# A change to a kernel

A Trainium2 kernel in Tile. Each change is traced through the code before it is run; then its result is given, and at the end why.

## The inputs

From the reference program:

~~~python
D_MODEL = 2048
BATCH = 1
SEQ = 512
DEPTH = 1
N_META = 16
SB_HEADS = 8
SB_HEAD_DIM = D_MODEL // 16
SB_WIDTH = SB_HEADS * SB_HEAD_DIM
POOL_WINDOWS = (2, 4, 8, 16)
POOL_GROUPS = len(POOL_WINDOWS)
POOL_WIDTH = D_MODEL // 2
POOL_GROUP_DIM = POOL_WIDTH // POOL_GROUPS
Q_BLOCK = 128
RMS_EPS = 1e-6
IN_SIZES = (SB_WIDTH, SB_WIDTH, SB_WIDTH, SB_WIDTH, POOL_WIDTH, POOL_WIDTH, D_MODEL, D_MODEL)
IN_COLS = sum(IN_SIZES)
DEPTH_2 = 2
MIX_WIDTH = D_MODEL
EPS = 1e-6
BLOCK = 128
NEG = -1e30
SWA_WIDTH = MIX_WIDTH // 2
SWA_HEAD_DIM = 64
SWA_Q_HEADS = SWA_WIDTH // SWA_HEAD_DIM
SWA_KV_HEADS = 2
SWA_GROUP = SWA_Q_HEADS // SWA_KV_HEADS
WINDOW = 128
MLA_WIDTH = MIX_WIDTH - SWA_WIDTH
MLA_V_DIM = 128
MLA_HEADS = MLA_WIDTH // MLA_V_DIM
MLA_NOPE_DIM = 128
MLA_ROPE_DIM = 64
MLA_QK_DIM = MLA_NOPE_DIM + MLA_ROPE_DIM
Q_LORA_RANK = 384
KV_LORA_RANK = 256
ROPE_THETA = 10000.0
A_Q = SWA_Q_HEADS * SWA_HEAD_DIM
A_KV = SWA_KV_HEADS * SWA_HEAD_DIM
A_GATE = SWA_WIDTH
def setup_inputs(seed=0):
    out = dict(first_inputs(seed))
    for name, value in second_inputs(seed + 1).items():
        if name != "x":
            out[name + "_2"] = value
    return out
def setup_inputs(seed=0):
    import zlib
    import numpy as np
    out = dict(_drawn_inputs(seed))
    spreads = {}
    factors = {'meta_tokens': 2.995,
     'norm_gain': 5.166,
     'attn_norm_g_2': 7.321,
     'swa_sinks_2': 29.784,
     'q_a_norm_g_2': 8.0,
     'kv_a_norm_g_2': 8.0,
     'final_norm_g_2': 8.096}
    for name, (base, spread) in spreads.items():
        noise = np.random.default_rng([zlib.crc32(name.encode()), seed]).standard_normal(out[name].shape)
        drawn = base * np.exp(spread * noise) if base else spread * noise
        out[name] = __import__('jax').numpy.asarray(drawn.astype(out[name].dtype))
    for name, factor in factors.items():
        out[name] = (out[name] * factor).astype(out[name].dtype)
    return out
~~~

## The kernel

This version passes the check below. Parts that the changes do not touch are left out, as marked.

~~~python
import numpy as np
import concourse.bass as bass
import concourse.tile as tile
from concourse import mybir
F32 = mybir.dt.float32
F32R = mybir.dt.float32r
AF = mybir.ActivationFunctionType
ALU = mybir.AluOpType
AX = mybir.AxisListType
PSUM = bass.MemoryType.PSUM
DRAM = bass.MemoryType.DRAM
P = 128
D = 2048
KT = D // P
S = 512
META = 16
NT = S + META
EPS = 1e-6
UW = NT
CH = 1024
STAGE_BUFS = 3
H_BUFS = 3
L_BUFS = 3
AHEAD = 2
U_BUFS = 74
SIDE_BANKS = 5
STEP = 2500
C_ID, C_TRI, C_MASK, C_D, C_COS, C_SIN, C_END = 0, 128, 256, 384, 1152, 1664, 2176
V_NG, V_FG, V_G0, V_G1, V_FG2, V_PS, V_QA, V_KV, V_SK, V_END = 0, 16, 32, 48, 64, 80, 88, 94, 98, 130
ZC0 = [0, 112, 240, 368, 496]
ZW = [512, 400, 272, 144, 16]
ZN = [128, 128, 128, 128, 16]
def mmcost(n):
    return max(108.0, 216.0 * n / 512)
class Unit:
    def __init__(self, chunks, body):
        self.chunks = chunks
        self.body = body
class K:
    def __init__(self, nc, tc, ins, out):
        self.nc, self.tc, self.i, self.out = nc, tc, ins, out
        self.clock = 0.0
        self.gens = []
        self.side_live = 0
        self.hold = None
        self.held = []
    def U(self, name, dt=F32):
        return self.up.tile([P, UW], dt, tag="u", name=name)
    def UR(self, name):
        return self.U(name, F32R)
    def small(self, name):
        return self.smp.tile([P, 4], F32, tag="sm", name=name)
    def bank(self, name):
        return self.pp.tile([P, 512], F32, tag="b", name=name)
    def side_bank(self, name):
        self.side_live += 1
        return self.bank(name)
    def done(self, n=1):
        self.side_live -= n
    def start(self, gen, ready=0.0):
        g = [gen, self.clock + ready, 0, False]
        self.gens.append(g)
        return g
    def advance(self, g):
        try:
            cost, delay, need = next(g[0])
            self.clock += cost
            g[1] = self.clock + delay
            g[2] = need
        except StopIteration:
            g[3] = True
            self.gens.remove(g)
    def poll(self):
        for g in list(self.gens):
            if g[1] <= self.clock and self.side_live + g[2] <= SIDE_BANKS:
                self.advance(g)
        if self.held and self.hold[3]:
            self.release()
    def need(self, *gs):
        for g in gs:
            while not g[3]:
                if self.side_live + g[2] > SIDE_BANKS:
                    others = [x for x in self.gens if x is not g]
                    self.advance(others[0])
                else:
                    self.advance(g)
    def run(self, plan):
        self.chunks = [c for u in plan if isinstance(u, Unit) for c in u.chunks]
        self.ci = self.si = self.di = 0
        self.staged, self.split_w = {}, {}
        for u in plan:
            if isinstance(u, Unit):
                for cost in u.body():
                    self.clock += cost
                    self.poll()
            else:
                u()
    def fetch(self, n):
        while self.di < min(n, len(self.chunks), self.si + STAGE_BUFS):
            ap = self.chunks[self.di]
            half = isinstance(ap, tuple)
            ap = ap[0] if half else ap
            w = ap.shape[-1]
            t = self.wp.tile([P, CH], F32, tag="ws", bufs=STAGE_BUFS, name="ws")
            cuts = [0, 256, w] if self.di == 0 else [0, w]
            for a, b in zip(cuts, cuts[1:]):
                self.nc.sync.dma_start(t[:, a:b], ap[:, a:b])
            self.staged[self.di] = (t, w, half)
            self.di += 1
    def ahead(self, n):
        n = min(n, len(self.chunks))
        while self.si < n:
            self.fetch(self.si + 1)
            t, w, half = self.staged.pop(self.si)
            h = self.wp.tile([P, CH], F32R, tag="wh", bufs=H_BUFS, name="wh")
            if half:
                h3 = h.rearrange("p (k c) -> p k c", c=P)
                t3 = t[:, :w].rearrange("p (k c) -> p k c", c=64)
                self.nc.scalar.copy(h3[:, :, :64], t3)
                self.nc.vector.tensor_tensor(h3[:, :, 64:], t3, h3[:, :, :64].bitcast(F32), ALU.subtract)
                self.split_w[self.si] = (h, None)
                self.si += 1
                continue
            l = self.wp.tile([P, CH], F32R, tag="wl", bufs=L_BUFS, name="wl")
            cuts = [0, 256, w] if self.si == 0 else [0, w]
            for a, b in zip(cuts, cuts[1:]):
                self.nc.scalar.copy(h[:, a:b], t[:, a:b])
                self.nc.vector.tensor_tensor(l[:, a:b], t[:, a:b], h[:, a:b].bitcast(F32), ALU.subtract)
                if self.si == 0 and a == 0:
                    self.first()
            self.split_w[self.si] = (h, l)
            self.si += 1
    def chunk(self):
        self.ahead(self.ci + 1 + AHEAD)
        self.fetch(len(self.chunks))
        w = self.split_w.pop(self.ci)
        self.ci += 1
        return w
    def mm3(self, out, a, b, start, stop, skip=False):
        (ah, al), (bh, bl) = a, b
        mm = self.nc.tensor.matmul
        mm(out, ah, bh, start=start, stop=False, skip_group_check=skip)
        mm(out, ah, bl, start=False, stop=False, skip_group_check=skip)
        mm(out, al, bh, start=False, stop=stop, skip_group_check=skip)
    def low(self, l, src, h, eng=None):
        (eng or self.nc.vector).tensor_tensor(l, src, h.bitcast(F32), ALU.subtract)
    def split(self, h, l, src, eng=None):
        self.nc.scalar.copy(h, src)
        self.low(l, src, h, eng)
    def gemm(self, chunk, kts, rhs, outs, first, last, off=0, m=P, stride=None):
        st = stride or m
        wh, wl = chunk
        for n, kt in enumerate(kts):
            sl = slice(off + n * st, off + n * st + m)
            xh, xl = rhs[kt]
            a, z = first and n == 0, last and n == len(kts) - 1
            mm = self.nc.tensor.matmul
            for w, x, s, e in ((wh, xh, a, False), (wh, xl, False, False), (wl, xh, False, z)):
                for ps, lo, hi in outs:
                    mm(ps, w[:, sl], x[:, lo:hi], start=s, stop=e)
            if n % 2 == 1 or n == len(kts) - 1:
                yield (2 if n % 2 else 1) * 3 * sum(mmcost(hi - lo) for _, lo, hi in outs)
    def evacuate(self, f, b):
        if self.hold is not None and not self.hold[3]:
            self.held.append((f, b))
            if sum(len(x) if isinstance(x, list) else 1 for _, x in self.held) >= 6:
                self.release()
        else:
            f(b)
    def release(self):
        self.need(self.hold)
        self.hold = None
        for f, b in self.held:
            f(b)
        self.held.clear()
    def unit(self, src, rhs, evac, ntok=S, lo=0, kts=None, pre=None):
        nk = src.shape[-1] // P
        kts = kts or list(range(nk))
        chunks = [src[:, c:min(c + CH, nk * P)] for c in range(0, nk * P, CH)]
        def body():
            if pre:
                pre()
            if ntok <= 512:
                b = self.bank("pm")
                outs = [(b[:, :ntok], lo, lo + ntok)]
            else:
                h = ntok // 2
                b = [self.bank("pm"), self.bank("pm2")]
                outs = [(b[0][:, :h], lo, lo + h), (b[1][:, :h], lo + h, lo + ntok)]
            for c in range(len(chunks)):
                w = self.chunk()
                yield from self.gemm(w, kts[c * 8:c * 8 + 8], rhs, outs, c == 0, c == len(chunks) - 1)
            self.evacuate(evac, b)
        return Unit(chunks, body)
    def pair_unit(self, srcs, rhs, evacs, lo=0):
        chunks = [s[:, c * CH:c * CH + CH] for c in range(2) for s in srcs]
        def body():
            bs = [self.bank("pm") for _ in srcs]
            for c in range(2):
                for n, b in enumerate(bs):
                    w = self.chunk()
                    yield from self.gemm(w, list(range(c * 8, c * 8 + 8)), rhs, [(b[:, :S], lo, lo + S)], c == 0, c == 1)
                    if c == 1:
                        self.evacuate(evacs[n], b)
        return Unit(chunks, body)
    def rsqrt(self, ms, out, n, cost=0):
        nc = self.nc
        y = self.U("rsy")
        t = self.U("rst")
        nc.scalar.activation(y[:, :n], ms[:, :n], AF.Ln)
        nc.scalar.activation(y[:, :n], y[:, :n], AF.Exp, scale=-0.5)
        yield cost, 2500, 0
        nc.vector.tensor_tensor(t[:, :n], y[:, :n], y[:, :n], ALU.mult)
        nc.vector.scalar_tensor_tensor(t[:, :n], t[:, :n], -0.5, ms[:, :n], ALU.mult, ALU.mult)
        nc.vector.scalar_tensor_tensor(out[:, :n], t[:, :n], 1.5, y[:, :n], ALU.add, ALU.mult)
    def colsum(self, accs, n, name, ones=None):
        accs = accs if isinstance(accs, list) else [accs]
        pcs = [(0, n)] if n <= 512 else [(0, n // 2), (n // 2, n)]
        r = []
        for a, b in pcs:
            ps = self.side_bank(name)
            for x, acc in enumerate(accs):
                self.nc.tensor.matmul(ps[:, :b - a], self.ones if ones is None else ones, acc[:, a:b], start=x == 0, stop=x == len(accs) - 1)
            r.append((ps, a, b))
        return r
    def rms_gen(self, acc, n, nfeat, out, delay=8000, fast=False):
        ones = None
        if not fast:
            yield 0, delay, 0
            acc, ones = self.halves(acc, n), self.trir[:, P:]
            delay = 2500
        yield 0, delay, 2
        ms = self.U("ms")
        for ps, a, b in self.colsum(acc, n, "pms", ones):
            sc = 1.0 / nfeat if fast else -1.0 / nfeat
            self.nc.vector.tensor_scalar(ms[:, a:b], ps[:, :b - a], sc, EPS, ALU.mult, ALU.add)
            self.done()
        yield from self.rsqrt(ms, out, n, (4 if fast else 2) * mmcost(n))
    def halves(self, acc, n):
        h, l = self.UR("ach"), self.UR("acl")
        self.split(h[:, :n], l[:, :n], acc[:, :n])
        return [h, l]
    def addto(self, acc, src, n, first):
        if first:
            self.nc.gpsimd.tensor_copy(acc[:, :n], src[:, :n])
        else:
            self.nc.gpsimd.tensor_tensor(acc[:, :n], acc[:, :n], src[:, :n], ALU.add)
    def sigmoid_of(self, p, n=S):
        nc = self.nc
        e = self.U("sg")
        nc.vector.tensor_scalar(e[:, :n], p, -80.0, None, ALU.max)
        nc.scalar.activation(e[:, :n], e[:, :n], AF.Exp, scale=-1.0)
        nc.scalar.activation(e[:, :n], e[:, :n], AF.Ln, bias=1.0)
        nc.scalar.activation(e[:, :n], e[:, :n], AF.Exp, scale=-1.0)
        return e
    def build(self):
        nc, tc, i = self.nc, self.tc, self.i
        with tc.tile_pool(name="cst", bufs=1) as cp, tc.tile_pool(name="wp", bufs=1, reuse_waits="tile") as self.wp, \
                tc.tile_pool(name="up", bufs=U_BUFS, reuse_waits="tile") as self.up, \
                tc.tile_pool(name="smp", bufs=16, reuse_waits="tile") as self.smp, \
                tc.tile_pool(name="pp", bufs=8, space=PSUM, reuse_waits="tile") as self.pp, \
                tc.tile_pool(name="dp", bufs=1, space=DRAM) as self.dp, tc.manual_schedule():
            nc.scalar.preload_act_table_set("natural_log_exp_and_others")
            self.vec = cp.tile([P, V_END], F32, name="vec")
            self.cst = cp.tile([P, C_END], F32, name="cst")
# ... lines 266 to 269 left out
            self.ones = cp.tile([P, P], F32, name="ones")
            nc.vector.memset(self.ones, 1.0)
            self.trir = cp.tile([P, 2 * P], F32R, name="trir")
            self.rsb = cp.tile([P, NT], F32, name="rsb")
            self.rsq = cp.tile([P, S], F32, name="rsq")
            self.rs1 = cp.tile([P, S], F32, name="rs1")
            self.v4 = [cp.tile([16, 2, P], F32R, name=f"v4_{n}") for n in range(2)]
            self.xs = [self.dp.tile([KT, P, S], F32, name=f"xs{n}") for n in range(2)]
# ... lines 278 to 281 left out
            self.run(plan)
    def vcol(self, base, n):
        return self.vec[:, base + n:base + n + 1]
    def block1(self, plan):
# ... lines 286 to 288 left out
        def load():
            acc = [self.U("acc0"), self.U("acc1")]
            xts = []
            for kt in range(KT):
                if kt in (1, 8, 12):
                    self.fetch((1, 8, 12).index(kt) + 1)
# ... lines 295 to 299 left out
            def scale_x():
                kt = len(self.X)
                xt = xts[kt]
                h, l = self.UR("xh"), self.UR("xl")
                g = self.vcol(V_NG, kt)
                nc.scalar.activation(h, xt, AF.Copy, scale=g)
                nc.vector.scalar_tensor_tensor(l, xt, g, h.bitcast(F32), ALU.mult, ALU.subtract)
                self.X.append((h, l))
            self.first = scale_x
            for n in range(3):
                self.ahead(n + 1)
                while len(self.X) < (8, 12, KT)[n]:
                    scale_x()
            def sums():
                nc.sync.dma_start(self.cst, i["cst"])
                for kt in range(KT):
                    sq = self.U("sq")
                    nc.scalar.activation(sq, xts[kt], AF.Square)
                    a, e = acc[kt % 2], (nc.gpsimd, nc.vector)[kt % 2]
                    if kt < 2:
                        e.tensor_copy(a, sq)
                    else:
                        e.tensor_tensor(a, a, sq, ALU.add)
                    if kt % 2:
                        yield 0, 1000, 0
                nc.scalar.copy(self.trir[:, :P], self.cst[:, C_TRI:C_TRI + P])
                nc.vector.tensor_scalar(self.trir[:, P:], self.ones, -1.0, None, ALU.mult)
                yield from self.rms_gen(acc, NT, D, self.rsb, 5000, True)
                nc.vector.tensor_scalar(self.rsq, self.rsb[:, META:], P ** -0.5, None, ALU.mult)
            self.hold = self.start(sums(), 15000)
        X = self.X
        hd = [dict() for _ in range(8)]
        self.oa = []
        def wt(n):
            return i["w_in"][n]
        def ev_gate(d, key):
            def f(b):
                p, gs = self.U("p"), self.U("gs")
                nc.vector.tensor_tensor(p[:, :S], b, self.rsb[:, META:], ALU.mult)
                e = self.sigmoid_of(p[:, :S])
                nc.gpsimd.tensor_tensor(gs[:, :S], p[:, :S], e[:, :S], ALU.mult)
                d[key] = gs
            return f
        def ev_q(d):
            def f(b):
                q, h, l = self.U("q"), self.UR("qh"), self.UR("ql")
                nc.vector.tensor_tensor(q[:, :S], b, self.rsq, ALU.mult)
                self.split(h[:, :S], l[:, :S], q[:, :S])
                d["q"] = (h, l)
            return f
        def full(b, name):
            t = self.U(name)
            h = NT // 2
            for n in range(2):
                nc.vector.tensor_tensor(t[:, n * h:n * h + h], b[n][:, :h], self.rsb[:, n * h:n * h + h], ALU.mult)
            return t
        def ev_k(d):
            def f(b):
                t, h, l = full(b, "k"), self.UR("kh"), self.UR("kl")
                self.split(h, l, t, nc.gpsimd)
                d["k"] = (h, l)
                self.start(self.stick(d))
            return f
        def ev_v(d):
            def f(b):
                d["v"] = full(b, "v")
            return f
        plan.append(load)
        for h in range(8):
            d = hd[h]
            d["n"] = h
            if h:
                plan.append(self.unit(wt(24 + h), X, ev_gate(d, "gs"), lo=META))
                plan.append(self.unit(wt(h), X, ev_q(d), lo=META))
            else:
                plan.append(self.pair_unit([wt(24), wt(0)], X, [ev_gate(d, "gs"), ev_q(d)], lo=META))
            plan.append(self.unit(wt(16 + h), X, ev_v(d), ntok=NT))
            plan.append(self.unit(wt(8 + h), X, ev_k(d), ntok=NT))
        merged = [None] * KT
        sm = {}
        def ev_m(n):
            def f(b):
                p = self.U("p")
                nc.vector.tensor_tensor(p[:, :S], b, self.rsb[:, META:], ALU.mult)
                sm[n] = self.sigmoid_of(p[:, :S])
            return f
        def ev_ya(n):
            def f(b):
                merged[n] = self.U("mg")
                nc.vector.tensor_tensor(merged[n][:, :S], b, sm.pop(n)[:, :S], ALU.mult)
            return f
        LAG = 4
        drain = lambda: self.need(*list(self.gens))
        for n in range(KT + LAG):
            if n < KT:
                plan.append(self.unit(wt(48 + n), X, ev_m(n), lo=META))
            if n == LAG - 1:
                plan.append(drain)
            if n >= LAG - 1 and n - LAG + 1 < KT:
                plan.append(self.unit(i["w_au"][n - LAG + 1], self.oa, ev_ya(n - LAG + 1)))
        self.op = []
        us, gps, ug = {}, {}, {}
        def ev_u(t):
            def f(b):
                u = full(b, "uf")
                g = t // 2
                w = 2 << g
                cur, k = u, 1
                while k < w:
                    nx = self.U("win")
                    lo = META - w + 2 * k
                    nc.gpsimd.tensor_tensor(nx[:, lo:], cur[:, lo:], cur[:, lo - k:NT - k], ALU.add)
                    cur, k = nx, 2 * k
                def rest():
                    yield 0, 1300 * (g + 1) + 500, 0
                    pl = self.U("pl")
                    nc.vector.scalar_tensor_tensor(pl[:, :S], cur[:, META:], 1.0 / w, u[:, META:], ALU.mult, ALU.subtract)
                    h, l = self.UR("plh"), self.UR("pll")
                    self.split(h[:, :S], l[:, :S], pl[:, :S])
                    us[t] = (h, l)
                ug[t] = self.start(rest())
            return f
        def mix(g):
            chunks = [i["w_pl"][g]]
            def body():
                w = self.chunk()
                self.need(ug.pop(2 * g), ug.pop(2 * g + 1))
                rhs = [us.pop(2 * g), us.pop(2 * g + 1)]
                for e in range(2):
                    b = self.bank("pm")
                    yield from self.gemm(w, [0, 1], rhs, [(b, 0, S)], True, True, off=e * P, stride=2 * P)
                    t = 2 * g + e
                    o, h, l = self.U("opf"), self.UR("oph"), self.UR("opl")
                    nc.vector.scalar_tensor_tensor(o[:, :S], b, self.vcol(V_PS, t), gps.pop(t)[:, :S], ALU.mult, ALU.mult)
                    self.split(h[:, :S], l[:, :S], o[:, :S])
                    self.op.append((h, l))
# ... lines 436 to 444 left out
        plan.append(self.unit(wt(64), X, ev_m(0), lo=META))
        plan.append(mix(3))
        ms = []
        def fold(n):
            t = merged[n]
            h, l = self.UR("mh"), self.UR("ml")
            self.split(h[:, :S], l[:, :S], t[:, :S], nc.gpsimd if n % 2 else None)
            ms.append((h, l))
            merged[n] = None
        def ev_yp(n):
            def f(b):
                t = self.U("yp")
                nc.vector.tensor_tensor(t[:, :S], b, sm.pop(n)[:, :S], ALU.mult)
                nc.gpsimd.tensor_tensor(merged[n][:, :S], merged[n][:, :S], t[:, :S], ALU.add)
                if n >= KT - 2:
                    self.need(st["fold"])
                    fold(n)
            return f
# ... lines 463 to 466 left out
        def start_fold():
            X.clear()
            def folds():
                for n in range(KT - 2):
                    fold(n)
                    yield 0, 600, 0
            st["fold"] = self.start(folds())
# ... lines 474 to 476 left out
        acc = {}
        def ev_out(n):
            def f(b):
                if n == 0:
                    self.op.clear()
                    acc[0], acc[1] = self.U("acc1"), self.U("acc2")
                xr, hs, fg = xres.pop(n), self.U("hs"), self.U("fgx")
                nc.vector.tensor_tensor(hs[:, :S], b, xr[:, :S], ALU.add)
                nc.scalar.activation(fg[:, :S], hs[:, :S], AF.Copy, scale=self.vcol(V_FG, n))
                nc.sync.dma_start(self.xs[0][n], fg[:, :S])
                h, l = self.UR("xh"), self.UR("xl")
                g = self.vcol(V_G0, n)
                nc.scalar.activation(h[:, :S], fg[:, :S], AF.Copy, scale=g)
                nc.vector.scalar_tensor_tensor(l[:, :S], fg[:, :S], g, h[:, :S].bitcast(F32), ALU.mult, ALU.subtract)
                for a, t in ((0, hs), (1, fg)):
                    sq = self.U("sq")
                    nc.scalar.activation(sq[:, :S], t[:, :S], AF.Square)
                    self.addto(acc[a], sq, S, n == 0)
                self.X.append((h, l))
            return f
        xres = {}
        def pre_x(n):
            def f():
                xres[n] = self.U("xr")
                nc.sync.dma_start(xres[n][:, :S], i["xT"][n][:, META:])
            return f
        for n in range(KT):
            plan.append(self.unit(i["w_out"][n], ms, ev_out(n), pre=pre_x(n)))
        def rms2():
            ms.clear()
            self.norm = self.hold = self.start(self.rms_both(acc))
        plan.append(rms2)
    def rms_both(self, acc):
        nc = self.nc
        yield 0, 6000, 0
# ... lines 512 to 528 left out
    def stick(self, d):
# ... lines 530 to 547 left out
        rest = [self.UR("sph"), self.UR("spl")], [self.UR("ah"), self.UR("al")], [self.UR("ch"), self.UR("cl")]
        off = {2: 0, 3: 272, 4: 416}
        def place(which, b):
            if b >= 2:
                return [t[:ZN[b], off[b]:off[b] + ZW[b]] for t in rest[which]]
            return [t[:, :ZW[b]] for t in (self.UR("sh"), self.UR("sl"))]
        def mask(t, b):
            dw = min(112 if b == 0 else P, ZW[b])
            base = META if b == 0 else 0
            nc.gpsimd.affine_select(t[:ZN[b], :dw], t[:ZN[b], :dw], [[1, dw]], ALU.is_gt, 0.0, base=base, channel_multiplier=-1)
        def scores(b):
            nb, w, c0 = ZN[b], ZW[b], ZC0[b]
            z[b] = self.side_bank("z")
            o = z[b][:nb, :w]
            ks, qs = slice(b * P, b * P + nb), slice(c0, S)
            self.mm3(o, (k[0][:, ks], k[1][:, ks]), (q[0][:, qs], q[1][:, qs]), True, True, True)
            a = spa[b] = self.U("spa")[:nb, :w]
            nc.scalar.activation(a, o, AF.Abs)
            nc.scalar.activation(a, a, AF.Exp, scale=-1.0)
            nc.scalar.activation(a, a, AF.Ln, bias=1.0)
            return 3 * mmcost(w)
        def soft(b):
            nb, w = ZN[b], ZW[b]
            s = spf[b] = spa.pop(b)
            nc.vector.scalar_tensor_tensor(s, z[b][:nb, :w], 0.0, s, ALU.max, ALU.add)
            mask(s, b)
            return 0
        def halves(b):
            s = spf[b]
            sp[b] = place(0, b)
            self.split(sp[b][0], sp[b][1], s, nc.gpsimd if b < 2 else None)
            if b == 4:
                cum[4] = sp[4]
            elif b:
                n2 = ZN[b + 1]
                nc.gpsimd.tensor_tensor(s[:n2, P:], s[:n2, P:], spf.pop(b + 1), ALU.add)
            return 0
        def later(b):
            cum[b] = place(2, b)
            self.split(cum[b][0], cum[b][1], spf[b])
            return 0
        def weights(b):
# ... lines 590 to 595 left out
            for t, b2, lhs in parts:
                lo = ZC0[b2] - ZC0[b]
                for x in range(2):
                    mm(o[:nb, lo:lo + ZW[b2]], lhs, t[x], start=False, stop=b2 == b and x == 1, skip_group_check=True)
                    c += mmcost(ZW[b2])
            a = af[b] = self.U("af")[:nb, :w]
# ... lines 602 to 607 left out
        def probs(b):
            am[b] = place(1, b)
            self.split(am[b][0], am[b][1], af.pop(b))
            return 0
        W, Z = weights, scores
        for ops, need in (
            (((Z, 4), (Z, 3)), 1),
            (((soft, 4), (soft, 3), (Z, 2)), 1),
# ... lines 616 to 624 left out
        ):
            c = 0
            for f, b in ops:
                c += f(b)
            yield c, STEP, need
        k = q = None
        yield 0, 1500, 1
        spf.clear()
        rest[0].clear()
        rest[2].clear()
        o = self.side_bank("o")
        c = 0
        for n, (x, y) in enumerate(((0, 0), (0, 1), (1, 0))):
            for b in range(5):
                vv = v4[:, x] if b == 4 else (vh, vl)[x][:, b * P:b * P + P]
                mm(o[:, ZC0[b]:S], vv, am[b][y], start=n == 0 and b == 0, stop=n == 2 and b == 4, skip_group_check=True)
                c += mmcost(ZW[b])
        t, h, l = self.U("of"), self.UR("oh"), self.UR("ol")
        nc.vector.tensor_tensor(t[:, :S], o, d.pop("gs")[:, :S], ALU.mult)
        self.done()
        yield c, 1500, 0
        self.split(h[:, :S], l[:, :S], t[:, :S])
        self.oa.append((h, l))
    def layer(self, plan, l):
        nc, i = self.nc, self.i
        X = self.X
        w2 = i["w_in_2"][l]
        st = {}
        def rs_ready():
            if self.norm is not None:
                self.need(self.norm)
                self.norm = None
                nc.vector.tensor_scalar(self.rsq, self.rsb[:, :S], 64 ** -0.5, None, ALU.mult)
        def scaled(b, name, rs=None):
            rs_ready()
            t = self.U(name)
            nc.vector.tensor_tensor(t[:, :S], b, (self.rsb if rs is None else rs)[:, :S], ALU.mult)
            return t
        def ev_ka(b):
            t = scaled(b, "kf")
            st["K"] = []
            for kv in range(2):
                hh, ll = self.UR("khh"), self.UR("kll")
                src = t[64 * kv:64 * kv + 64, :S]
                own, oth = slice(64 * kv, 64 * kv + 64), slice(64 - 64 * kv, 128 - 64 * kv)
                nc.scalar.copy(hh[own, :S], src)
                nc.scalar.copy(hh[oth, :S], src)
                self.low(ll[own, :S], src, hh[own, :S])
                self.low(ll[oth, :S], src, hh[own, :S])
                st["K"].append((hh, ll))
        def ev_va(b):
            st["gv"] = self.start(va_gen(scaled(b, "vf")))
# ... lines 677 to 692 left out
        def stack(t):
            sa, sb = self.UR("sa"), self.UR("sb")
            nc.scalar.copy(sa[:64, :S], t[:64, :S])
            nc.scalar.copy(sb[64:, :S], t[64:, :S])
            self.low(sa[64:, :S], t[:64, :S], sa[:64, :S])
            self.low(sb[:64, :S], t[64:, :S], sb[64:, :S])
            return sa, sb
        qs = {}
        self.ya = ya = []
        def ev_qa(n):
            def f(b):
                qs[n] = stack(scaled(b, "qf", self.rsq))
            return f
        def gate(b):
            p, gs = scaled(b, "p"), self.U("gs")
            e = self.sigmoid_of(p[:, :S])
            nc.gpsimd.tensor_tensor(gs[:, :S], p[:, :S], e[:, :S], ALU.mult)
            return gs
        def ev_ga(n):
            def f(b):
                self.need(st["gv"])
                self.swa_last = self.start(self.swa(l, n, qs.pop(n), gate(b), st["K"][n // 4], st["V"][n // 4], ya), 3000)
            return f
        plan.append(self.pair_unit([w2[8], w2[9]], X, [ev_ka, ev_va]))
        for n in range(8):
            plan.append(self.unit(w2[n], X, ev_qa(n)))
            plan.append(self.unit(w2[10 + n], X, ev_ga(n)))
        cf = {"q": [], "k": []}
        cn = {"q": [], "k": []}
        accs = {}
        def ev_c(key, n, last):
            def f(b):
                t = scaled(b, "cf")
                if n == 0:
                    accs[key] = self.U("cacc")
                sq = self.U("sq")
                nc.scalar.activation(sq[:, :S], t[:, :S], AF.Square)
                self.addto(accs[key], sq, S, n == 0)
                cf[key].append(t)
                if last:
                    st["g" + key] = self.start(norm_c(key))
            return f
        def norm_c(key):
            rc = self.U("rc")
            nf = len(cf[key])
            yield from self.rms_gen(accs.pop(key), S, nf * P, rc, 4000)
            if key == "q":
                nc.vector.tensor_scalar(rc[:, :S], rc[:, :S], 192 ** -0.5, None, ALU.mult)
            base = V_QA + 3 * l if key == "q" else V_KV + 2 * l
            for n in range(nf):
                t = cf[key][n]
                h, lo = self.UR("cnh"), self.UR("cnl")
                nc.vector.scalar_tensor_tensor(t[:, :S], t[:, :S], self.vcol(base, n), rc[:, :S], ALU.mult, ALU.mult)
                self.split(h[:, :S], lo[:, :S], t[:, :S])
                cn[key].append((h, lo))
            cf[key].clear()
            yield 0, 0, 0
        def rope(x, n, use):
            t1, t2 = self.U("rp1"), self.U("rp2")
            yield 0, 800, 0
            nc.gpsimd.tensor_tensor(t1[:n, :S], x[:n, :S], self.cos[:n], ALU.mult)
            for a in range(0, n, 32):
                o = a + 32 if a % 64 == 0 else a - 32
                nc.vector.tensor_tensor(t2[o:o + 32, :S], x[a:a + 32, :S], self.sin[a:a + 32], ALU.mult)
            yield 0, 2500, 0
            nc.gpsimd.tensor_tensor(t1[:n, :S], t1[:n, :S], t2[:n, :S], ALU.add)
            yield 0, 1500, 0
            use(t1)
        def kr_unit():
            src = i["w_kr"][l]
            chunks = [(src[:, :512],), (src[:, 512:],)]
            def body():
                b = self.bank("pm")
                for c in range(2):
                    w = self.chunk()[0]
                    for n in range(8):
                        for p in range(2):
                            mm = nc.tensor.matmul
                            mm(b, w[:, n * P:n * P + P], X[8 * c + n][p][:, :S], start=c + n + p == 0, stop=c + n + p == 9)
                        yield 2 * mmcost(S)
                rs_ready()
                x, t = self.U("krf"), self.U("krt")
                nc.scalar.copy(t[:64, :S], b[64:])
                nc.vector.tensor_tensor(x[:64, :S], b[:64], t[:64, :S], ALU.add)
                nc.vector.tensor_tensor(x[:64, :S], x[:64, :S], self.rsb[:64, :S], ALU.mult)
                def use(r):
                    h, lo = self.UR("krh"), self.UR("krl")
                    nc.scalar.copy(h[:64, :S], r[:64, :S])
                    nc.scalar.copy(h[64:, :S], r[:64, :S])
                    self.low(lo[:64, :S], r[:64, :S], h[:64, :S])
                    self.low(lo[64:, :S], r[:64, :S], h[:64, :S])
                    st["KR"] = (h, lo)
                st["gr"] = self.start(rope(x, 64, use))
            return Unit(chunks, body)
        for n in range(3):
            plan.append(self.unit(w2[18 + n], X, ev_c("q", n, n == 2)))
        for n in range(2):
            plan.append(self.unit(w2[21 + n], X, ev_c("k", n, n == 1)))
        plan.append(kr_unit())
        gb = {}
        def ev_gb(n):
            def f(b):
                gb[n] = gate(b)
            return f
        for n in range(8):
            plan.append(self.unit(w2[23 + n], X, ev_gb(n)))
        self.yb = yb = {}
        pr = {}
        def head(h):
            hh, ll = self.UR("mh"), self.UR("ml")
            def f(b):
                nc.scalar.copy(hh[:, :S], b)
                self.low(ll[:, :S], b, hh[:, :S])
            return (hh, ll), f
        def proj(n):
            w = i["w_mla"][l, n]
            chunks = [w[:, 0:768], w[:, 768:1536], w[:, 1536:2176]]
            def body():
                if n == 0:
                    self.need(st["gq"], st["gk"], st["gr"])
                cq, ck = cn["q"], cn["k"]
                d = {}
                pr[n] = d
                c = self.chunk()
                b = self.bank("pm")
                yield from self.gemm(c, [0, 1, 2], cq, [(b, 0, S)], True, True)
                x = self.U("qrf")
                nc.scalar.copy(x[:, :S], b)
                def use(r):
                    d["qr"] = stack(r)
                d["gr"] = self.start(rope(x, P, use))
                b = self.bank("pm")
                d["qn0"], f = head(0)
                yield from self.gemm(c, [0, 1, 2], cq, [(b, 0, S)], True, True, off=384)
                f(b)
                c = self.chunk()
                b = self.bank("pm")
                d["kn0"], f = head(0)
                yield from self.gemm(c, [0, 1], ck, [(b, 0, S)], True, True, off=512)
                f(b)
                vs = []
                for half in range(2):
                    b = self.bank("pm")
                    for t in range(2):
                        ts = slice((2 * half + t) * P, (2 * half + t) * P + P)
                        for kt in range(2):
                            ws = slice(kt * 256, kt * 256 + 256)
                            self.mm3(b[:, t * 256:t * 256 + 256], (ck[kt][0][:, ts], ck[kt][1][:, ts]),
                                     (c[0][:, ws], c[1][:, ws]), kt == 0, kt == 1)
                        yield 6 * 109
                    pv, f = head(0)
                    f(b)
                    vs.append(pv)
                d["v"] = vs
                self.start(self.mla(l, 2 * n, d, st["KR"], gb.pop(2 * n), yb), 8000)
                c = self.chunk()
                b = self.bank("pm")
                d["qn1"], f = head(1)
                yield from self.gemm(c, [0, 1, 2], cq, [(b, 0, S)], True, True)
                f(b)
                b = self.bank("pm")
                d["kn1"], f = head(1)
                yield from self.gemm(c, [0, 1], ck, [(b, 0, S)], True, True, off=384)
                f(b)
                self.start(self.mla(l, 2 * n + 1, d, st["KR"], gb.pop(2 * n + 1), yb), 8000)
                if n == 3:
                    cn["q"].clear()
                    cn["k"].clear()
            return Unit(chunks, body)
        part = {}
        def ev_wa(n):
            def f(b):
                xr = xres.pop(n)
                part[n] = self.U("part")
                nc.vector.tensor_tensor(part[n][:, :S], b, xr[:, :S], ALU.add)
            return f
        xres = {}
        def pre_x(n):
            def f():
                for j in ([0, 1] if n == 0 else [n + 1] if n + 1 < KT else []):
                    xr = xres[j] = self.U("xr")
                    nc.sync.dma_start(xr[:, :S], self.xs[l][j])
                    if l == 0:
                        nc.gpsimd.tensor_tensor(xr[:, :S], xr[:, :S], self.rs1, ALU.mult)
            return f
        def clear_x():
            self.need(self.swa_last)
            X.clear()
            st.pop("K")
            st.pop("V")
        plan.append(clear_x)
        wo = i["w_out_2"][l]
        at = {0: [0], 3: [1], 7: [2], 10: [3]}
        for n in range(KT):
            for p in at.get(n, []):
                plan.append(proj(p))
            plan.append(self.unit(wo[n][:, :CH], ya, ev_wa(n), pre=pre_x(n)))
        ybl = []
        def drain():
            ya.clear()
            self.need(*list(self.gens))
            ybl.extend(yb[n] for n in range(8))
            yb.clear()
        plan.append(drain)
        acc = {}
        def ev_wb(n):
            def f(b):
                if n == 0:
                    acc[0] = self.U("xacc")
                x = self.U("x1")
                nc.vector.tensor_tensor(x[:, :S], b, part.pop(n)[:, :S], ALU.add)
                sq = self.U("sq")
                nc.scalar.activation(sq[:, :S], x[:, :S], AF.Square)
                self.addto(acc[0], sq, S, n == 0)
                nc.sync.dma_start(self.xs[1][n], x[:, :S])
                h, lo = self.UR("xh"), self.UR("xl")
                g = self.vcol(V_G1, n)
                nc.scalar.activation(h[:, :S], x[:, :S], AF.Copy, scale=g)
                nc.vector.scalar_tensor_tensor(lo[:, :S], x[:, :S], g, h[:, :S].bitcast(F32), ALU.mult, ALU.subtract)
                X.append((h, lo))
            return f
        if l == 0:
            for n in range(KT):
                plan.append(self.unit(wo[n][:, CH:], ybl, ev_wb(n)))
            def end():
                ybl.clear()
                self.norm = self.hold = self.start(self.rms_gen(acc.pop(0), S, D, self.rsb))
            plan.append(end)
            return
        H = S // 2
        xg = {}
        def ev_last(n, t):
            def f(b):
                if n == 0:
                    acc[t] = [self.U("xacc")]
                x, sq = self.U("x2"), self.U("sq")
                if n % 2 == 0:
                    xg[n // 2, t] = self.U("xg")
                nc.vector.tensor_tensor(x[:, :H], b[:, :H], part[n][:, t * H:t * H + H], ALU.add)
                def rest():
                    yield 0, 1200, 0
                    nc.scalar.activation(sq[:, :H], x[:, :H], AF.Square)
                    if n < KT - 1:
                        self.addto(acc[t][0], sq, H, n == 0)
                    else:
                        acc[t].append(sq)
                    nc.scalar.activation(xg[n // 2, t][:, n % 2 * H:n % 2 * H + H], x[:, :H], AF.Copy, scale=self.vcol(V_FG2, n))
                g = self.start(rest())
                if n == KT - 1:
                    self.need(g)
                    g = self.start(finish(t))
                    if t:
                        self.need(g)
            return f
        def store(t, n, x):
            dst = self.out[2 * n:2 * n + 2].rearrange("a p c -> p a c")[:, :, t * H:t * H + H]
            (nc.sync, nc.scalar)[n % 2].dma_start(dst, x[:, :S].rearrange("p (a c) -> p a c", a=2))
        def finish(t):
            rs = self.U("rsl")
            late = []
            yield from self.rms_gen(acc.pop(t), H, D, rs, 5000, True)
            for n in range(KT // 2):
                x = xg.pop((n, t))
                x3 = x[:, :S].rearrange("p (a c) -> p a c", a=2)
                eng = nc.gpsimd if n % 3 == 1 else nc.vector
                eng.tensor_tensor(x3, x3, rs[:, :H].unsqueeze(1).to_broadcast([P, 2, H]), ALU.mult)
                late.append((n, x))
                if len(late) > 1 or t:
                    store(t, *late.pop(0))
                yield 0, 2600, 0
            for x in late:
                store(t, *x)
        for t in range(2):
            for n in range(KT):
                plan.append(self.unit(wo[n][:, CH:], ybl, ev_last(n, t), ntok=H, lo=t * H))
    def swa(self, l, n, S2, gs, kk, vv, ya):
        nc = self.nc
        mm = nc.tensor.matmul
        ps, pr = {}, {}
        D0 = self.cst[:, C_D:C_D + 512]
        D1 = self.cst[:, C_D + 256:C_D + 768]
        for a in range(2):
            yield 0, 0, 2
            hd = 2 * n + a
            slope = 2.0 ** (-8.0 * (hd + 1) / 16)
            s = [self.side_bank("s0"), self.side_bank("s1")]
            for qb in range(4):
                k0 = max(0, P * (qb - 1))
                o = s[qb // 2][:, (qb % 2) * 256:(qb % 2) * 256 + 256]
                q = S2[a][:, qb * P:qb * P + P]
                mm(o, q, kk[0][:, k0:k0 + 256], start=True, stop=False)
                mm(o, q, kk[1][:, k0:k0 + 256], start=False, stop=True)
            pb = [self.U("p0"), self.U("p1")]
            m, sm, es = self.small("m"), self.small("sm"), self.small("es")
            sink = self.vcol(V_SK, 16 * l + hd)
            for c in range(2):
                nc.vector.scalar_tensor_tensor(pb[c][:, :S], (D0, D1)[c], -slope, s[c], ALU.mult, ALU.add)
                nc.vector.tensor_reduce(m[:, 2 * c:2 * c + 2], pb[c][:, :S].rearrange("p (a b) -> p a b", a=2), AX.X, ALU.max)
            nc.vector.tensor_scalar(m, m, sink, -1.0, ALU.max, ALU.mult)
            self.done(2)
            yield 8 * 109, 3000, 0
            for qb in range(4):
                t = pb[qb // 2][:, (qb % 2) * 256:(qb % 2) * 256 + 256]
                nc.scalar.activation(t, t, AF.Exp, bias=m[:, qb:qb + 1], accum_out=sm[:, qb:qb + 1])
            nc.scalar.activation(es, m, AF.Exp, bias=sink)
            yield 0, 2000, 0
            nc.vector.tensor_tensor(sm, sm, es, ALU.add)
            nc.vector.reciprocal(sm, sm)
            for qb in range(4):
                t = pb[qb // 2][:, (qb % 2) * 256:(qb % 2) * 256 + 256]
                nc.gpsimd.tensor_scalar(t, t, sm[:, qb:qb + 1], 1.0, ALU.mult, ALU.mult)
            pr[a] = pb
        S2 = None
        yield 0, 3000, 2
        pt = {}
        for a in range(2):
            t = [self.side_bank("t0"), self.side_bank("t1")]
            pb = pr.pop(a)
            def tr(kb, qb):
                half = 0 if qb == kb + 1 or kb == 0 and qb == 0 else 1
                c = (kb % 2) * 256 + (qb - kb) * P
                s = (qb % 2) * 256 + half * P
                nc.tensor.transpose(t[kb // 2][:, c:c + P], pb[qb // 2][:, s:s + P], self.ident)
            pt[a] = []
# ... lines 1017 to 1028 left out
        y, h, lo = self.U("yf"), self.UR("yh"), self.UR("yl")
        t = self.U("yt")
        os = [self.side_bank("o0"), self.side_bank("o1")]
        for a in range(2):
            o = os[a]
            for x, (kb, q) in enumerate((kb, q) for kb in range(4) for q in range(2)):
                w = 256 if kb < 3 else P
                c = (kb % 2) * 256
                mm(o[:, kb * P:kb * P + w], vv[:, kb * P:kb * P + P], pt[a][kb // 2][q][:, c:c + w],
                   start=x == 0, stop=x == 7, skip_group_check=True)
            r, r2 = slice(64 * a, 64 * a + 64), slice(64 - 64 * a, 128 - 64 * a)
            nc.scalar.copy(t[r, :S], o[r2])
            nc.vector.tensor_tensor(y[r, :S], o[r], t[r, :S], ALU.add)
        nc.gpsimd.tensor_tensor(y[:, :S], y[:, :S], gs[:, :S], ALU.mult)
        self.done(2)
        yield 16 * 109, 4000, 0
        self.split(h[:, :S], lo[:, :S], y[:, :S], nc.gpsimd)
        ya.append((h, lo))
    def mla(self, l, hd, d, kr, gs, yb):
# ... lines 1048 to 1051 left out
        yield 0, 0, 3
        self.need(d["gr"])
        qn, kn, qr = d[f"qn{a}"], d[f"kn{a}"], d["qr"][a]
        s = [self.side_bank("s") for _ in range(3)]
# ... lines 1056 to 1067 left out
        for qb in (3, 2, 0, 1):
# ... lines 1069 to 1071 left out
            dg = o[:, w - P:]
            nc.vector.tensor_tensor(dg, dg, self.maskneg, ALU.add)
            nc.vector.tensor_reduce(ms[:, qb:qb + 1], o, AX.X, ALU.max, negate=True)
        yield c, 3000, 0
        for qb in (3, 2, 0, 1):
# ... lines 1077 to 1088 left out
        for qb in (3, 2, 0, 1):
            bk, c0 = place[qb]
            t = pb[bk][:, c0:c0 + (qb + 1) * P]
            nc.gpsimd.tensor_scalar(t, t, sm[:, qb:qb + 1], 1.0, ALU.mult, ALU.mult)
        yield 0, 5000, 3
        where = {0: (0, 0), 1: (1, 0), 3: (1, 384), 2: (2, 0)}
# ... lines 1095 to 1112 left out
        for x in range(3):
            v, p = ((0, 0), (0, 1), (1, 0))[x]
            for kb in range(4):
# ... lines 1116 to 1119 left out
                mm(o[:, kb * P:], vt[:, vc:vc + P], pt[n][p][:, c0:c0 + w],
                   start=x == 0 and kb == 0, stop=x == 2 and kb == 3, skip_group_check=True)
                c += mmcost(w)
        y, h, lo = self.U("yf"), self.UR("yh"), self.UR("yl")
        nc.vector.tensor_tensor(y[:, :S], o, gs[:, :S], ALU.mult)
        self.done()
        yield c, 1500, 0
        self.split(h[:, :S], lo[:, :S], y[:, :S], nc.gpsimd)
        yb[hd] = (h, lo)
def layouts(v):
    c = np.ascontiguousarray
    f = np.float32
    def coltiles(w, n):
        k = w.shape[0] // P
        return c(w[:, :n * P].reshape(k, P, n, P).transpose(2, 1, 0, 3).reshape(n, P, k * P))
    def cols(g):
        return g.reshape(-1, P).T
    a = {}
    hs = np.concatenate([v["meta_tokens"], v["x"][0]], axis=0)
    a["xT"] = c(hs.T.reshape(KT, P, NT))
    a["w_in"] = coltiles(v["w_in"][0], 80)
    a["w_au"] = coltiles(v["w_attn_up"][0], 16)
# ... lines 1142 to 1146 left out
    a["w_in_2"] = np.stack([coltiles(full[l], 31) for l in range(2)])
    a["w_kr"] = c(w2[:, :, 2944:3008].reshape(2, KT, P, 64).transpose(0, 2, 1, 3).reshape(2, P, KT * 64))
    a["w_out_2"] = np.stack([coltiles(v["w_out_2"][l], 16) for l in range(2)])
    qb = v["w_q_b_2"].reshape(2, 3, P, 8, 192)
# ... lines 1151 to 1180 left out
    k[:, C_COS:C_COS + S] = np.tile(cs, (4, 1))
# ... lines 1182 to 1184 left out
def kernel(**inputs):
    import concourse.bacc as bacc
    from concourse.bass_utils import run_bass_kernel_spmd
    arrays = layouts({n: np.asarray(t) for n, t in inputs.items()})
    nc = bacc.Bacc("TRN2", target_bir_lowering=False, num_devices=1)
    ins = {n: nc.dram_tensor(n, t.shape, mybir.dt.from_np(t.dtype), kind="ExternalInput").ap() for n, t in arrays.items()}
    out = nc.dram_tensor("out", (KT, P, S), F32, kind="ExternalOutput").ap()
    with tile.TileContext(nc) as tc:
        K(nc, tc, ins, out).build()
    res = run_bass_kernel_spmd(nc, [arrays], core_ids=[0])
    o = res.results[0]["out"].reshape(D, S)
    return np.ascontiguousarray(o.T).reshape(1, S, D)
~~~

## The check

Each version is built for the chip and then run in the instruction-level simulator with its race detector on. The run must end, and the outputs must be finite and agree with the reference within bounds. A version can fail by a data race, a semaphore race, a deadlock, NaN or inf, wrong values, a read of memory that it has not written, or a refusal by the build. The simulator fills memory that was never written with NaN and refuses most reads of bytes that still belong to an earlier tile. Tile gives a tile its slot at its first write; tiles of one tag take their slots in the order in which the code first writes them, while other ready work may be reordered; a deadlock over slots is found when the kernel is built.

## Change 1, to the kernel above

~~~diff
--- before.py
+++ after.py
@@ -920,37 +920,42 @@
             plan.append(end)
             return
         H = S // 2
-        xg = {}
-        def ev_last(n, t):
+        NL = H_BUFS
+        xg, kept = {}, {}
+        def ev_last(n, lo, hi):
             def f(b):
                 if n == 0:
-                    acc[t] = [self.U("xacc")]
+                    acc[0] = self.U("xacc")
+                w = hi - lo
                 x, sq = self.U("x2"), self.U("sq")
-                if n % 2 == 0:
-                    xg[n // 2, t] = self.U("xg")
-                nc.vector.tensor_tensor(x[:, :H], b[:, :H], part[n][:, t * H:t * H + H], ALU.add)
+                nc.vector.tensor_tensor(x[:, :w], b[:, :w], part[n][:, lo:hi], ALU.add)
                 def rest():
                     yield 0, 1200, 0
-                    nc.scalar.activation(sq[:, :H], x[:, :H], AF.Square)
-                    if n < KT - 1:
-                        self.addto(acc[t][0], sq, H, n == 0)
-                    else:
-                        acc[t].append(sq)
-                    nc.scalar.activation(xg[n // 2, t][:, n % 2 * H:n % 2 * H + H], x[:, :H], AF.Copy, scale=self.vcol(V_FG2, n))
+                    nc.scalar.activation(sq[:, :w], x[:, :w], AF.Square)
+                    if n == 0:
+                        nc.gpsimd.tensor_copy(acc[0][:, lo:hi], sq[:, :w])
+                    elif n < KT - 1:
+                        nc.gpsimd.tensor_tensor(acc[0][:, lo:hi], acc[0][:, lo:hi], sq[:, :w], ALU.add)
+                    for t in range(lo // H, hi // H):
+                        key = n // 2, t
+                        if key not in xg:
+                            xg[key] = self.U("xg")
+                        c = t * H - lo
+                        nc.scalar.activation(xg[key][:, n % 2 * H:n % 2 * H + H], x[:, c:c + H], AF.Copy, scale=self.vcol(V_FG2, n))
                 g = self.start(rest())
                 if n == KT - 1:
                     self.need(g)
-                    g = self.start(finish(t))
-                    if t:
+                    g = self.start(finish(lo // H, [acc[0][:, lo:hi], sq]))
+                    if hi == S:
                         self.need(g)
             return f
         def store(t, n, x):
             dst = self.out[2 * n:2 * n + 2].rearrange("a p c -> p a c")[:, :, t * H:t * H + H]
             (nc.sync, nc.scalar)[n % 2].dma_start(dst, x[:, :S].rearrange("p (a c) -> p a c", a=2))
-        def finish(t):
+        def finish(t, accs):
             rs = self.U("rsl")
             late = []
-            yield from self.rms_gen(acc.pop(t), H, D, rs, 5000, True)
+            yield from self.rms_gen(accs, H, D, rs, 0 if t else 2000, True)
             for n in range(KT // 2):
                 x = xg.pop((n, t))
                 x3 = x[:, :S].rearrange("p (a c) -> p a c", a=2)
@@ -959,12 +964,22 @@
                 late.append((n, x))
                 if len(late) > 1 or t:
                     store(t, *late.pop(0))
-                yield 0, 2600, 0
+                yield 0, 600, 0
             for x in late:
                 store(t, *x)
+        def half(n, t):
+            def body():
+                if not t:
+                    kept[n] = self.chunk()
+                b = self.bank("pm")
+                yield from self.gemm(kept[n], range(8), ybl, [(b[:, :H], t * H, t * H + H)], True, True)
+                ev_last(n, t * H, t * H + H)(b)
+            return Unit([] if t else [wo[n][:, CH:]], body)
+        for n in range(KT - NL):
+            plan.append(self.unit(wo[n][:, CH:], ybl, ev_last(n, 0, S)))
         for t in range(2):
-            for n in range(KT):
-                plan.append(self.unit(wo[n][:, CH:], ybl, ev_last(n, t), ntok=H, lo=t * H))
+            for n in range(KT - NL, KT):
+                plan.append(half(n, t))
     def swa(self, l, n, S2, gs, kk, vv, ya):
         nc = self.nc
         mm = nc.tensor.matmul
~~~

### Trace

1. Hunks in order.
- `NL = H_BUFS` (3), `kept`, and one `xg` dict keyed `(n // 2, t)`.
- `ev_last(n, lo, hi)`: a single `acc[0]` of 512 columns replaces the per-half accumulators, and `xg` tiles are created inside `rest`.
- `finish(t, accs)`: takes its sums as an argument. The delay before the column sum becomes `0 if t else 2000`, and the loop yield becomes `0, 600, 0`.
- `half(n, t)`: a new unit on 256 columns, one "pm" bank, weights kept in `kept[n]`.
- Plan: 13 full units (n = 0..12), then `half` for n = 13, 14, 15 with t = 0, then the same with t = 1.

2. Do the kept weights outlive their slots? Each of these units has one chunk of 1024 columns, so with N chunks in all, n = 13, 14, 15 are N-3, N-2, N-1. At n = 13, `self.ahead(self.ci + 1 + AHEAD)` reaches N, so all three are split there. "wh" and "wl" have three slots each, and the slots taken over belonged to N-6..N-4, whose matmuls were issued by units 10..12. No later chunk exists, so nothing asks for their slots before the t = 1 passes. `Unit([] if t else [...])` keeps the chunk order equal to the plan order. Closed.

3. Are the new matmuls legal and complete? `gemm(kept[n], range(8), ybl, [(b[:, :H], t * H, t * H + H)], True, True)` iterates a range of length 8 and reads `w[:, 0:1024]`. The first matmul has `start=True`, and the last (`n == 7`, wl by xh) has `stop=True`. The output is 256 fp32 columns in one bank, inside the PSUM page's limit of 512. Full units use `ntok=512`, one bank. Closed.

4. `acc[0]`: is every column written before it is read, and in order?
- n = 0 copies columns 0:512; n = 1..12 add 0:512; halves 13 and 14 add 0:256 at t = 0 and 256:512 at t = 1. n = 15 is passed as `sq`.
- `rest` for n = 14 must be emitted before `finish` reads. A half unit yields 2·3·108 = 648 four times, 2592 in all. In unit 15 the poll at +648 takes `rest` to its yield with 1200, and the poll at +1944 runs its body. So it precedes the evacuation of n = 15.
- `self.need(g)` emits n = 15's own `rest`.
Tile orders the accesses that share bytes. Closed.

5. `xg` indices. Full n = 0: `range(0, 2)` makes (0,0) and (0,1), with c = 0 and 256. n = 12 makes (6,0) and (6,1), first halves. Half n = 13 with t = 1: lo = 256, `range(1, 2)`, c = 0, writing columns 256:512 of (6,1). n = 14 and 15 make and fill (7,t). Every pair is full before `finish(t)` starts. Live "u" tiles come to roughly 16 ybl, 16 part, 16 xg and a few temporaries, under 74. Closed.

6. Does `finish(0)` get emitted to its end? Only `poll` advances it, because `if hi == S: self.need(g)` applies to `finish(1)` alone. The t = 1 passes used to number 16 units; now there are 3, that is 12 polls. Take the clock as 0 at the start of `finish(0)`, with polls every 648:
- Poll 1, 648: enters `rms_gen`, `yield 0, delay, 2` with delay 2000; ready at 2648.
- Polls 2 to 4 (1296, 1944, 2592): not ready.
- Poll 5, 3240: `colsum`, `ms`, then `rsqrt` yields cost 4·108 = 432 and delay 2500. The clock becomes 3672; ready at 6172.
- Polls 6 to 8 (4320, 4968, 5616): not ready.
- Poll 9, 6264: rest of `rsqrt`, loop n = 0, ready at 6864.
- Poll 10, 6912: n = 1, `store(0, 0)`, ready at 7512.
- Poll 11, 7560: n = 2, `store(0, 1)`, ready at 8160.
- Poll 12, 8208: n = 3, `store(0, 2)`, ready at 8808.
The `rest` generators add no cost. After poll 12 the t = 1 evacuation of n = 15 follows.

7. Can the final `need` drive it on? In `need`, the generator passed is advanced by `self.advance(g)`. Others advance only when `self.side_live + g[2] > SIDE_BANKS`. Here side_live is 0, since `finish(0)` released its bank at poll 5, and g[2] is at most 2 against 5. So `finish(1)` runs alone to its end, with no poll inside `need`. The plan's last entry is `half(15, 1)`, and `run` has no drain after its loop.

Lines 278 to 281, just before `self.run(plan)`, are left out. They could hold a later plan entry, but none is shown, and nothing printed finishes the generators.

8. Consequence. `finish(0)` stays suspended after n = 3. Iterations n = 4..7 and the trailing `for x in late` are never emitted. Missing are `store(0, 3)` through `store(0, 7)`: output row tiles 6 to 15, columns 0:256. No other instruction writes these bytes of `out`, since `finish(1)` stores only columns 256:512. The earlier loop had 16·2592 = 41472 of clock against about 5000 + 2500 + 8·2600, so it finished without a drain. The shortened one needs about 2000 + 432 + 2500 + 8·600 and has 12 polls totalling 7776 plus 432. Even the cut to 600 does not fit.

9. Remaining places. `finish(1)` with delay 0 reads `acc[0][:, 256:512]` and `sq`, both emitted before it. VectorE and GpSimd multiplies act on SBUF tiles only. The `store` queues are SP and Activation, unchanged. The undriven generator leaves no half-open PSUM group, and no hang follows from it.

10. Weighing. The kept slots, the accumulator columns and the `xg` keys close. The unfinished `finish(0)` does not depend on the schedule: it is decided by the clock when the program is written out. Ten row tiles of the first 256 tokens are never stored, and never-written memory holds NaN in the simulator, so the forecast is non-finite outputs. The reservations are an unseen plan entry in lines 278 to 281, or an output buffer that starts at finite values and would show as wrong values.

Verdict before the run: it produces NaN or inf (chance of passing: 7 in 100).

### Result

The version produced NaN or inf.

~~~text
output 0 (1, 512, 2048): relative error nan (under 2e-2 is asked for); farthest at (0, 0, 768): nan for -2.9126336574554443; 327680 of 1048576 elements are not finite
~~~

## Trying a fix

Steps 6 to 8 found it. The 327680 non-finite elements are 10 row tiles x 128 x 256, the unsent `store(0, 3)` to `store(0, 7)`; feature 768 in (0, 0, 768) is the first row of tile 6. The last evacuation has to finish every live generator, `finish(0)` included.

~~~diff
--- before.py
+++ after.py
@@ -948,5 +948,5 @@
                     g = self.start(finish(lo // H, [acc[0][:, lo:hi], sq]))
                     if hi == S:
-                        self.need(g)
+                        self.need(*list(self.gens))
             return f
         def store(t, n, x):
~~~

The copied list holds `finish(0)` before `finish(1)`, so the suspended loop emits n = 4 to 7 and its stores, and then the second half runs to its end. Only `half(15, 1)` reaches this line with `hi == S` and `n == KT - 1`. With `side_live` at 0, the two banks `finish(1)` asks for fit under `SIDE_BANKS`, and no new tile is added. The remaining risk is a fault in the column sums or kept weights that NaN hid, and it looks small. Chance of passing: 93 in 100.

The patched version passed the check.

The run confirms that finishing the remaining generators at the last evacuation completes the output; the patched version was not run on a chip. It cures the fault and keeps the change. "The last evacuation has to finish every live generator" is too strong: a drain after the loop in `run` would also do. The patch emits the tail of `finish(0)` before the body of `finish(1)`; in change 1 that tail was not emitted at all.

## Why change 1 failed

A generator's body becomes instructions only when `poll` or `need` advances it, and `need` is bound to finish only what it is passed: it advances another generator only while side banks are short. That rule comes from the printed scheduler. Before the change, sixteen second-half units supplied the polls, since no drain is printed there either.

That unwritten memory is NaN comes from the check's text. A chip would be harmed too: the program contains no instruction that writes those output bytes.

The trace in hindsight. The forecast was right. Steps 6 and 7 decided it, and their counts hold.

Step 2 is false in "so all three are split there": with `AHEAD = 2`, N-3 is split at n = 11, N-2 at n = 12, and only N-1 at n = 13. Its conclusion stands, because each split takes a slot whose matmuls are already issued.

Steps 7 and 10 left open a plan entry in left-out lines and an output that starts finite. The exact count of non-finite elements settles both, and the patched version passed with only the final `need` widened.

To carry over. When a change shortens the work during which a polled generator emits its instructions, count the remaining polls against the generator's yields and delays. If they fall short, look for a later `need` or drain that drives every generator still alive to its end.
